# A change to a kernel

A Trainium2 kernel in raw Bass. Each change is traced through the code before it is run; then its result is given, and at the end why.

## The inputs

From the reference program:

~~~python
D_MODEL = 1024
BATCH = 1
SEQ = 512
DEPTH = 1
DEC_BATCH = 8
DEC_SEQ = 4
PAST_LEN = 4096
PAGE_SIZE = 128
SB_HEADS = 8
SB_HEAD_DIM = 64
SB_WIDTH = SB_HEADS * SB_HEAD_DIM
Q_BLOCK = 128
SB_BIAS_START = -2.0
RET_HEADS = 4
RET_QK_DIM = 128
RET_V_DIM = 256
RET_QK_WIDTH = RET_HEADS * RET_QK_DIM
RET_V_WIDTH = RET_HEADS * RET_V_DIM
RET_CHUNK = 128
ROPE_BASE = 10000.0
PEER_HEADS = 8
PEER_HALF = 128
PEER_QUERY_DIM = 2 * PEER_HALF
N_KEYS = 128
N_EXPERTS = N_KEYS * N_KEYS
PEER_TOPK = 16
PLE_DIM = 256
RMS_EPS = 1e-6
PROJ_SIZES = (SB_WIDTH, SB_WIDTH, SB_WIDTH, RET_QK_WIDTH, RET_QK_WIDTH, RET_V_WIDTH, RET_V_WIDTH, D_MODEL, D_MODEL)
PROJ_SPLITS = tuple(int(s) for s in np.cumsum(PROJ_SIZES)[:-1])
PROJ_WIDTH = int(sum(PROJ_SIZES))
kernel_name = "stickbreak_retention_peer_hybrid_step"
F32 = jnp.float32
~~~

The reference program's inputs, by name, type and shape:

~~~text
x_prompt: float32 [1, 512, 1024]
x_sample: float32 [8, 4, 1024]
cache_k: float32 [1, 320, 128, 8, 64]
cache_v: float32 [1, 320, 128, 8, 64]
state_ret: float32 [1, 8, 4, 128, 256]
page_table: int32 [8, 32]
p_prompt: float32 [1, 1, 512, 256]
p_sample: float32 [1, 8, 4, 256]
norm_mix_g: float32 [1, 1024]
w_in: float32 [1, 1024, 6656]
q_norm_g: float32 [1, 64]
k_norm_g: float32 [1, 64]
sb_bias: float32 [1, 8]
ret_norm_g: float32 [1, 4, 256]
w_a_up: float32 [1, 512, 1024]
w_b_up: float32 [1, 1024, 1024]
w_out: float32 [1, 1024, 1024]
norm_ffn_g: float32 [1, 1024]
peer_w_q: float32 [1, 1024, 2048]
peer_sub_keys: float32 [1, 8, 2, 128, 128]
peer_u: float32 [1, 16384, 1024]
peer_v: float32 [1, 16384, 1024]
norm_ple_g: float32 [1, 1024]
w_ple_gate: float32 [1, 1024, 1024]
w_ple: float32 [1, 256, 1024]
~~~

## The kernel

This version passes the check below. Parts that the changes do not touch are left out, as marked.

~~~python
from contextlib import ExitStack
import math
import concourse.bass as bass
from concourse import mybir
F32 = mybir.dt.float32
I32 = mybir.dt.int32
U32 = mybir.dt.uint32
ALU = mybir.AluOpType
ACT = mybir.ActivationFunctionType
AX = mybir.AxisListType
P = 128
D = 1024
DC = D // P
# ... lines 14 to 23 left out
PEER_H, TOPK, NKEY = 8, 16, 128
# ... lines 25 to 30 left out
SLOTS = PT * PEER_H + 2
def rows(t):
    return P if t < PT else NS
def const_layout():
    sizes = dict(ident=128, tri=128, ones=512, diag_mask=128, decay=RH * 128, q_decay=RH * 128,
# ... lines 36 to 46 left out
def const_array():
# ... lines 48 to 50 left out
    c["ident"][:] = np.eye(P)
# ... lines 52 to 117 left out
BLOCKS = [(0, range(0, 8)), (1, range(8, 16)), (2, range(16, 24)), (3, range(24, 32)), (PT, range(32, 34))]
BLOCK_OF = {i: k for k, (_, slots) in enumerate(BLOCKS) for i in slots}
LATE_IN = {t: g.no for g in GROUPS for t in g.late}
FIRST_SLOT = {t: slots[0] for t, slots in BLOCKS}
RING_AT = 5120
HREP_AT = RING_AT + TOPK * D
SA_AT = HREP_AT + 4 * D
SMALL_AT = SA_AT + 2048
XB_AT = SMALL_AT + 2944
ST_AT = XB_AT + D
KV_AT = ST_AT + RH * RV
W_AT = KV_AT + PT * D
# ... lines 130 to 134 left out
def memory_of(q):
    f, b, h = F_AT, KV_AT, HREP_AT
    if q == 0:
        return dict(hT=f, X0=h, JUNK0=h + 3072,
                    QT=f + 3328, QK=f + 4352, PARTS1=f + 5888, SQ=f + 6400, QG=f + 7424,
                    QTs=RING_AT + 15 * D, KTs=RING_AT + 15 * D + 128, Vs=RING_AT + 15 * D + 256,
# ... lines 141 to 160 left out
GATE_SLOT = {0: (15.0, 16.5), 1: (19.0, 20.5), 2: (27.0, 28.5), 3: (32.6, 33.1), PT: (33.3, 35.4)}
# ... lines 162 to 167 left out
SPANS = {0: (-2.0, -1.0), 1: (0.1, 13.9)}
def stage_times():
    out = {}
    for g in GROUPS:
        lo, hi = SPANS[g.no]
        total = sum(STAGE_LENGTH[g.no].values())
        at = 0.0
        for s, length in STAGE_LENGTH[g.no].items():
            out[g.no, s] = (lo + (hi - lo) * at / total, (hi - lo) * length / total / stage_units(g, s))
            at += length
    for t in GATE_ORDER:
        lo, hi = GATE_SLOT[t]
        out[t, "L"] = (lo, (hi - lo) / 7)
    lo, hi = out[0, "Q"][0] + 7.4 * out[0, "Q"][1], out[0, "K"][0] + 1.5 * out[0, "K"][1]
    out["decode"] = (lo, (hi - lo) / (DECODE_UNITS + 12))
    return out
STAGE_TIMES = stage_times()
def when(q, stage, unit):
    lo, one = STAGE_TIMES[q, stage]
    return lo + one * unit
def decode_when(unit):
    lo, one = STAGE_TIMES["decode"]
    return lo + one * unit
class Background:
    def __init__(self, *streams):
        self.streams = [[next(s, None), s] for s in streams]
    def until(self, s):
        while True:
            due = [x for x in self.streams if x[0] is not None and x[0] <= s]
            if not due:
                return
            first = min(due, key=lambda x: x[0])
            first[0] = next(first[1], None)
def bass_decoder_step(nc, ins, outs, consts):
    xd = nc.dram_tensor("x_after_mixer", (TOK, D), F32, kind="Internal").ap()
    h2d = nc.dram_tensor("h_for_experts", (TOK, D), F32, kind="Internal").ap()
    kd = nc.dram_tensor("turned_keys", (P, 2 * PEER_H * P), F32, kind="Internal").ap()
    md = nc.dram_tensor("sample_merge", (2, NS, D), F32, kind="Internal").ap()
    sd = nc.dram_tensor("second_tile_scores", (P, 2 * PEER_H * NKEY), F32, kind="Internal").ap()
    ctx = ExitStack()
    with ctx:
        arena = ctx.enter_context(nc.sbuf_tensor("arena", [P, END], F32))
        ps = ctx.enter_context(nc.psum_tensor("ps", [P, 8, 512], F32))
        def sem(name):
            return ctx.enter_context(nc.semaphore(name))
        def sems(name, n):
            return [sem(f"{name}{k}") for k in range(n)]
# ... lines 215 to 225 left out
        ident, eps, select = const("ident"), const("eps"), const("select")
# ... lines 227 to 239 left out
        nothing = small(2, len(STAGES) + 1)
# ... lines 241 to 255 left out
        ring = [mem(RING_AT + k * D, D) for k in range(TOPK)]
        HREP = mem(HREP_AT, 4, D)
        XB = mem(XB_AT, D)
        ST = mem(ST_AT, RH, RV)
        KT = [mem(KV_AT + D * t, HP, P) for t in range(PT)]
        V = [mem(KV_AT + D * t + 512, 512) for t in range(PT)]
        table = mem(RING_AT + 15 * D + 768, DECB * PAGES).bitcast(I32)
        SCORES_AT = {0: SA_AT, 1: SA_AT, 2: SB_AT, 3: SA_AT, PT: KV_AT + 3072}
        XBS, XLS = mem(KV_AT + 1024, D), mem(KV_AT + 2048, D)
        def slot_scores(i):
            t, slots = BLOCKS[BLOCK_OF[i]]
            return mem(SCORES_AT[t] + 256 * (i - slots[0]), 2, NKEY)
        done = {name: sem("done_" + name) for name in ("act", "dve")}
# ... lines 269 to 280 left out
        def act_done(act, k):
            act.activation(nothing[0:1, 0, k:k + 1], ident[0:1, 0:1], ACT.Copy).then_inc(done["act"], 1)
# ... lines 283 to 297 left out
        def pe_claims(pe, use):
# ... lines 299 to 301 left out
            return ps[:, b, :]
# ... lines 303 to 305 left out
        def wait_full(eng, use):
            eng.wait_ge(bank_full[use[0]], use[1] + 1)
            return ps[:, use[0], :]
# ... lines 309 to 315 left out
        own_step = {"dve": [sem("dve_step"), 0], "act": [sem("act_step"), 0]}
# ... lines 317 to 332 left out
        w_landed, w_piece_used = sems("w_landed", W_BUFS), sem("w_piece_used")
# ... lines 334 to 364 left out
        def project(pe, g, name, t, use, x, cs, nd=DC):
# ... lines 366 to 371 left out
        def sample_parts(pe, g, name, use, x, cs, nd=DC):
# ... lines 373 to 380 left out
        def keep_parts(act, parts, use, sum_before=None):
# ... lines 382 to 384 left out
            freed(act.activation(parts, bank, ACT.Copy), use)
# ... lines 386 to 456 left out
                    own = take(0), take(1), [[take(2), take(3)] for b in range(DECB)]
                plan[q, "T"] = work, *uses, own
            elif stage == "G":
                pr = Products(g, ["gb0", "gb1"], "projection", g.tiles, all_sampled(2))
                plan[q, "G"] = pr, [take_next(g, "turn") for _ in pr.order]
            elif stage == "M":
                plan[q, "M"] = Products(g, MERGE, "all", g.tiles, (0, 1, 2, 3, 4, 6) if g.sample else (5, 7))
            elif stage == "O":
                turned = {(t, k): take_next(g, "all") for t in g.late for k in range(2)}
                pr = Products(g, ["wo0", "wo1"], "all", g.tiles, (0, 1) if PT in g.late else ())
                plan[q, "O"] = turned, pr, {(t, k): take_next(g, "all") for t in g.late for k in range(2)}
            elif stage == "K":
                key_turn = [take(2 + k % 2) for k in range(4)] if g is FIRST else []
                q_items = [(c, t) for c in range(4) for t in g.late]
                q_use = [take(n % 2) for n in range(len(q_items))]
                t_use = [take(2) for _ in q_items]
                s_own = take(4) if PT in g.late else None
                s_use = [take(3) if t != PT else s_own for c, t in q_items]
                plan[q, "K"] = key_turn, q_items, q_use, t_use, s_use
                for n, (c, t) in enumerate(q_items):
                    w_last[q, f"wq{c}"] = q_use[n]
        for t in GATE_ORDER:
            if t != PT:
                plan[t, "L"] = dict(emb_turn=take(2), turn=[take(3), take(4)], gate=[take(0), take(1)], emb=[take(2), take(3)])
        plan[PT, "L"] = dict(emb_turn=take(2), emb=[take(3), take(4)], sum=[take(0), take(1)], turn=take(2),
                             part=[take(0), take(1)], gate=[take(2), take(0)])
        consts_in, ident_in, small_in = sem("consts_in"), sem("ident_in"), sem("small_in")
        x_in = sems("x_in", 3)
        n_root, n_xn = sem("n_root"), sem("n_normed")
        q_sq, q_sum, q_root, q_tok = sem("q_squares"), sem("q_sums"), sem("q_root"), sem("q_tokens")
        k_stored, v_stored = sems("k_stored", 3), sem("v_stored")
        a_logits, a_ln, a_soft, a_arg, a_weights = (
            sem("a_" + n) for n in ("logits", "ln", "softplus", "argument", "weights"))
        keys_in, values_in = sems("keys_in", 4), sems("values_in", 4)
        pages_listed = sem("d_pages_listed")
        q_parts, keys_turned = sem("d_query_parts"), sem("d_keys_turned")
        q_block, scores_done, zn_ln, an_arg, an_put = (
            sem("d_" + n) for n in ("q_block", "scores_done", "new_ln", "new_argument", "new_weights"))
        z_put, z_ln, total_put, arg_put = (sem("d_" + n) for n in ("logits", "ln", "total", "argument"))
        w_put, values_used, o_copied, o_kept = (sem("d_" + n) for n in ("weights", "values_used", "o_copied", "o_kept"))
        r_rot = sem("r_rotated")
        t_scores, t_q, t_k, t_state, t_root = (
            sem("t_" + n) for n in ("scores", "q_decayed", "k_decayed", "state", "root"))
        ts_masked, ts_k, ts_scores, ts_state = (sem("ts_" + n) for n in ("q_masked", "k_masked", "scores", "state"))
        state_in, state_out, ret_stored = sems("state_in", 2), sems("state_out", 2), sem("ret_stored")
        g_ready = sem("g_ready")
        m_product, m_merged, ms_stored, ms_in = (sem("m_" + n) for n in ("product", "merged", "sample_stored", "sample_in"))
        xo_in, gain_in = sem("xo_in"), sem("gain_in")
        o_added, o_root, o_h2, xd_stored, h2_stored = (
            sem("o_" + n) for n in ("added", "root", "h2", "x_stored", "h2_stored"))
        table_in = sem("table_in")
        kd_stored, sd_stored, sd_in = sem("kd_stored"), sem("second_scores_stored"), sem("second_scores_in")
        keys_loaded, k_sample = sem("peer_keys_in"), sem("peer_sample_scores")
        l_gate_in, l_emb_in, l_x_in, l_sum, l_root, l_inv, l_y, y_stored = (
            sem("l_" + n) for n in ("gate_weights", "emb_weights", "x_in", "sum", "root", "inverse", "y", "y_stored"))
        l_p_in = sems("l_p_in", 2)
# ... lines 513 to 518 stand in the diff
            pr, turn = plan[0, "Q"]
            return turn[[x[1:] for x in pr.turned(2)].index((c, PT))]
        def gated(t):
            return GATE_ORDER.index(t)
        def x_count(q, k):
            return sum(g.no <= q and g.n > k for g in GROUPS)
        k_store_no = [(g.no, m) for g in GROUPS for m, (n, c, t) in enumerate(plan[g.no, "Q"][0].turned(2)) if c == 1]
        def k_stores_done(eng, q, m, buf):
            n = sum(f % 3 == buf and (e, f) < (q, m) for e, f in k_store_no)
            if n:
                eng.wait_ge(k_stored[buf], 16 * n)
        def products(g):
            return [(n, c, t) for n, (c, t) in enumerate(plan[g.no, "M"].order) if c % 2]
        def product_no(g, c, t):
            return sum(len(products(e)) for e in GROUPS[:g.no]) + [x[1:] for x in products(g)].index((c, t)) + 1
        def area(g):
            a = memory_of(g.no)
            q_no, w, n, wl = g.no, g.width, g.n, g.late_width
            z = 1024 if q_no else 512
            shapes = dict(hT=(DC, w), X0=(n, D), JUNK0=(D,), QT=(HP, P * len(g.tiles)), QTs=(HP, NS), KTs=(HP, NS), Vs=(512,),
                          SQ=(2, 512), QG=(2, 512), QK=(3, 512), PARTS1=(512,), Z=(2, z), E=(2, z), oaT=(HP, P * len(g.tiles)),
                          QBT=(RH, w), KBT=(RH, w), SD=(2, P), QS=(2, P), KD=(2, P), KB=(n, 512), VB=(n, D),
                          RC=(2, 512), RS=(2, 512), QR=(n, 512), PARTS4=(512,), JUNK5=(RV,), SB=(2, RH, RV),
                          QM=(RH, DECB, NS), KM=(2, RH, P), QSs=(RH, NS), SDs=(RH, NS), OBT=(DC, w), GATE=(2, 512),
                          PARTS6=(512,), SG=(n, 512), SGA=(D,), M=(3, D), MTMP=(2, 512), PARTS7=(512,), MT=(DC, wl), H2=(len(g.late), D),
                          GAIN=(D,), hT2=(DC, wl), PARTS8=(512,), KEYS=(2 * PEER_H, P),
                          KEYT=(2 * PEER_H, P), QROW=(2, 512), QP=(2, 4, P))
            out = {name: mem(at, *shapes[name]) for name, at in a.items() if name != "X"}
            return dict(out, X=[mem(at, D) for at in a["X"]])
        AREA = [area(g) for g in GROUPS]
        KP = [[mem(RING_AT + D * (2 * k + a), 2, 512) for a in range(2)] for k in range(2)]
        KT_BUFS = 3
        KPT = mem(RING_AT + 4 * D, KT_BUFS, D)
        Qp = mem(RING_AT + (4 + KT_BUFS) * D, 2, 4, HP, NS)
        Zd, Ed, Cd = (mem(RING_AT + 8 * D + 512 * k, 512) for k in range(3))
        Ad, Qd = Ed, mem(RING_AT + 8 * D + 1536, 4, HP, NS)
        AdT = mem(RING_AT + 10 * D, 4, 2, 2, 32)
        Od = mem(RING_AT + 10 * D + 512, 512)
        VP = [[mem(RING_AT + D * (11 + 2 * k + a), 2, 512) for a in range(2)] for k in range(2)]
        QTs, KTs, Vs = (AREA[0][name] for name in ("QTs", "KTs", "Vs"))
        KIDX, VIDX = (mem(F_AT + 10072 + 128 * k, 2 * DECODE_UNITS).bitcast(I32) for k in range(2))
        page_row = mem(RING_AT + 8 * D, 2, 2 * DECODE_UNITS)
        def halves(i):
            return (1, 0) if i % 3 == 1 else (0, 1)
        def turn_no(i, a):
            return 2 * i + halves(i).index(a)
        WG = [mem(W_AT, DC, 512), mem(W_AT + 4096, DC, 512)]
        WE, XL, XT = mem(F_AT + 2048, 2, D), mem(F_AT + 4096, D), mem(F_AT + 5120, DC, P)
        GT, PBT, JUNKL = mem(F_AT + 6144, 2, 512), mem(F_AT + 7424, 2, P), mem(KV_AT, D)
        PB = [mem(F_AT + 7168, PLE), mem(F_AT + 7680, PLE)]
        PBS, PARTS9 = mem(F_AT + 7936, PLE), mem(KV_AT + 3072, 2, 512)
        def gated_x(t):
            return {PT - 1: XB, PT: XLS}.get(t, XL)
        def suffix_banks(t, hb):
            per = 512 // (hb * P)
            out, hi = [], t + 1
            while hi > 0:
                out.append(range(max(hi - per, 0), hi))
                hi -= per
            return out
        def turn_tile(pe, src, n, use, chunks):
            bank = pe_claims(pe, use)
            for k in range(chunks):
                last = pe.transpose(bank[:, k * P:k * P + n], src[0:n, k * P:(k + 1) * P], ident[0:n, 0:n])
# ... lines 583 to 624 left out
        def pe_attention(pe, g):
# ... lines 626 to 629 left out
            def scores(s):
                t, hb, h = g.attended[s]
                for odd in range(2):
                    bank = pe_claims(pe, score[s][odd])
                    for j in range(t + 1):
                        for k in range(odd, hb, 2):
                            hd, lo, at = h * hb + k, 64 * odd, (j * (hb // 2) + k // 2) * P
                            last = pe.matmul(bank[:, at:at + P], KT[j][lo:lo + 64, hd // 2, :], a["QT"][lo:lo + 64, hd // 2, g.at(t)],
# ... lines 638 to 651 left out
            def outputs(s):
# ... lines 653 to 655 left out
                for k in range(hb):
                    hd = h * hb + k
                    lo, at = 64 * (hd % 2), k // 2 * P
                    for j in range(t + 1):
                        w = (j * hb + k) * P
                        last = pe.matmul(bank[lo:lo + 64, at:at + P], V[j][:, hd * HD:(hd + 1) * HD], a["Z"][:, s % 2, w:w + P],
# ... lines 662 to 674 left out
        def pe_decode(pe):
            d = plan["decode"]
            def spread_queries():
# ... lines 678 to 680 left out
                for m in range(4):
                    for k in range(4):
                        last = pe.matmul(bank[32 * k:32 * k + 32, m * P:(m + 1) * P], ident[:, 32 * m:32 * m + 32],
                                         QTs.rearrange("p h n -> p (h n)"), start=True, stop=True)
                filled(last, use)
            def scores(p, r):
# ... lines 687 to 694 left out
                for m in range(4):
                    for hp in range(HP):
                        c = 4 * hp + m
                        last = pe.matmul(ps[32 * hp:32 * hp + 32, 6, r * P:(r + 1) * P].rearrange("p (j a i) -> p j a i", j=2, a=2),
# ... lines 699 to 709 left out
            def new_weights(b):
# ... lines 711 to 713 left out
                filled(pe.transpose(bank[0:NS, 0:NS], An[0:NS, :], ident[0:NS, 0:NS]), use)
# ... lines 715 to 722 left out
            def turn_weights(p):
# ... lines 724 to 726 left out
                own = ident.rearrange("p (h a s t) -> p s a h t", a=2, s=2, t=DECT)
# ... lines 728 to 734 left out
            def weigh_values(p, r):
                b, m = p // 2, p % 2
                i = 4 * p + r
                if r == 0:
                    wait_free(pe, d["weights", p])
                    if m == 0:
# ... lines 741 to 743 left out
                        pe.matmul(ps[0:NS, 7, :], AnT[0:NS, :], Vs[0:NS, :], start=True, stop=False, skip_group_check=True)
                for a in range(2):
                    pe.wait_ge(values_in[2 * (i % 2) + a], 16 * (i // 2 + 1))
                    for j in range(2):
                        k = 2 * a + j
                        last = pe.matmul(ps[32 * k:32 * k + 32, 7, :], AdT[:, r, j, a, :], VP[i % 2][a][:, j, :],
# ... lines 750 to 887 left out
        def pe_queries(pe, g):
# ... lines 889 to 891 left out
            for k in range(len(key_turn)):
# ... lines 893 to 897 left out
                for c in range(4):
                    last = pe.transpose(bank[:, c * P:(c + 1) * P], a["KEYS"][:, 4 * k + c, :], ident)
                filled(last, key_turn[k])
            def scores(n):
# ... lines 902 to 906 left out
                bank = pe_claims(pe, s_use[n]) if t != PT or c == 0 else ps[:, s_use[n][0], :]
# ... lines 908 to 943 left out
        def pe_turn_embedding(pe, t, src):
            u, n = plan[t, "L"], rows(t)
            bank = pe_claims(pe, u["emb_turn"])
            for c in range(2):
                last = pe.transpose(bank[:, c * P:c * P + n], src[0:n, c * P:(c + 1) * P], ident[0:n, 0:n])
            filled(last, u["emb_turn"])
        def pe_gating(pe, t):
# ... lines 951 to 956 left out
            if t == PT - 1:
                pe.wait_ge(x_added, 2 * BLOCK_OF[FIRST_SLOT[t]] + 2)
# ... lines 959 to 975 left out
        def pe_gating_sample(pe):
# ... lines 977 to 990 left out
            for c in range(DC):
                if c % 4 == 0:
                    pe.wait_ge(l_sum, c // 4 + 1)
                last = pe.transpose(bank[:, c * NS:(c + 1) * NS], XLS[0:NS, c * P:(c + 1) * P], ident[0:NS, 0:NS])
# ... lines 995 to 1024 left out
        def act_norm(act, g):
# ... lines 1026 to 1028 left out
            for i, t in enumerate(g.items):
# ... lines 1030 to 1036 left out
                act.activation(stat2[0:r, i:i + 1], stat[0:r, i:i + 1], ACT.Sqrt, bias=eps[0:r, :], scale=1.0 / D).then_inc(n_root, 1)
        def act_qkv(act, g):
# ... lines 1039 to 1054 left out
            def evacuate(m):
# ... lines 1056 to 1061 left out
                freed(act.activation(dst, bank, ACT.Copy, scale=(HD ** -0.5 if c == 0 else 1.0)), turn[m])
# ... lines 1063 to 1066 left out
            def keep_values(t):
                bank = wait_full(act, pr.use[2, t])
                freed(act.activation((V[t] if t != PT else a["Vs"])[0:rows(t), :], bank[0:rows(t), :], ACT.Copy), pr.use[2, t])
# ... lines 1070 to 1091 left out
        def act_attention(act, g):
# ... lines 1093 to 1109 left out
            def keep(s):
# ... lines 1111 to 1113 left out
                freed(act.activation(a["oaT"][:, h * k:(h + 1) * k, g.at(t)], src, ACT.Copy), out[s])
# ... lines 1115 to 1129 left out
        def act_decode(act):
            d = plan["decode"]
            def keep_queries():
                use = d["queries", 0]
                bank = wait_full(act, use)
                freed(act.activation(Qd.rearrange("p m h n -> p (m h n)"), bank, ACT.Copy), use)
# ... lines 1136 to 1153 left out
            def keep_new_weights(b):
# ... lines 1155 to 1158 left out
                freed(act.activation(AnT[0:NS, :], bank[0:NS, 0:NS], ACT.Copy), use)
# ... lines 1160 to 1165 left out
            def keep_weights(p):
# ... lines 1167 to 1170 left out
                freed(act.activation(AdT.rearrange("p r j a n -> p (r j a n)"), bank, ACT.Copy), use)
            def copy_output(b):
# ... lines 1173 to 1175 left out
                act.activation(Od, ps[:, 7, :], ACT.Copy).then_inc(o_copied, 1)
# ... lines 1177 to 1196 left out
        def act_rope(act, g):
# ... lines 1198 to 1201 left out
            def evacuate(m):
# ... lines 1203 to 1205 left out
                freed(act.activation(dst, bank, ACT.Copy, scale=(1.0 if c == 0 else RK ** -0.5)), turn[m])
            for x in range(len(pr.order) + 4):
# ... lines 1208 to 1213 left out
                if x < len(pr.order) and x not in number:
# ... lines 1215 to 1218 left out
                    freed(act.activation(dst, bank[0:rows(t), :], ACT.Copy), pr.use[c, t])
        def act_retention(act, g):
            q, a = g.no, AREA[g.no]
            work, sc, ob, st, own = plan[q, "T"]
            def k_decayed(m):
# ... lines 1224 to 1226 left out
                act.activation(a["KD"][:, m % 2, :], a["KB"][:, g.items.index(t), h * P:(h + 1) * P], ACT.Copy,
                               scale=const("k_decay")[:, h:h + 1]).then_inc(t_k, 1)
            squared = []
            def keep(src, r, i, h, use, last):
# ... lines 1231 to 1234 left out
                ins_ = act.activation(a["VB"][0:r, i, h * RV:(h + 1) * RV], src, ACT.Copy)
# ... lines 1236 to 1296 left out
        def act_output(act, g):
            q, a = g.no, AREA[g.no]
            turned, pr, turned2 = plan[q, "O"]
            def keep_turned(dst, uses, t):
                for k in range(2):
                    src = wait_full(act, uses[t, k]).rearrange("p (c n) -> p c n", c=4)[:, :, 0:rows(t)]
                    freed(act.activation(dst[:, 4 * k:4 * k + 4, g.late_at(t)], src, ACT.Copy), uses[t, k])
            def root(i):
# ... lines 1305 to 1308 left out
                act.activation(stat2[0:r, 8 + i:9 + i], stat[0:r, 8 + i:9 + i], ACT.Sqrt, bias=eps[0:r, :], scale=1.0 / D).then_inc(o_root, 1)
# ... lines 1310 to 1327 left out
        def act_queries(act, g):
            q, a = g.no, AREA[g.no]
            key_turn, items, q_use, t_use, s_use = plan[q, "K"]
            def keep_queries(n):
# ... lines 1332 to 1336 left out
                freed(act.activation(a["QROW"][0:r, n % 2, :], bank[0:r, :], ACT.Copy), q_use[n])
            def keep_turned(n):
# ... lines 1339 to 1347 left out
                freed(act.activation(a["QP"][:, n % 2, :, 0:rows(t)], src, ACT.Copy), t_use[n])
# ... lines 1349 to 1353 left out
            def keep_scores(n):
# ... lines 1355 to 1357 left out
                if t == 3:
                    act.wait_ge(soft_put, FIRST_SLOT[1] + 2 * c + 2)
                bank = wait_full(act, s_use[n])
                freed(act.activation(score_place(n), bank, ACT.Copy), s_use[n])
            for k in range(len(key_turn)):
# ... lines 1363 to 1365 left out
                freed(act.activation(a["KEYT"][:, 4 * k:4 * k + 4, :], bank.rearrange("p (c n) -> p c n", c=4), ACT.Copy), key_turn[k])
# ... lines 1367 to 1383 left out
        def act_keep_embedding(act, t):
# ... lines 1385 to 1387 left out
            freed(act.activation(PBT[:, :, 0:n], src, ACT.Copy), u["emb_turn"])
        def act_root(act, x, n):
            link_act(act, act.activation(JUNKL[0:n, :], x[0:n, :], ACT.Square, accum_out=stat[0:n, 72:73]))
            exp_table[0] = False
            act.activation(stat2[0:n, 72:73], stat[0:n, 72:73], ACT.Sqrt, bias=eps[0:n, :], scale=1.0 / D).then_inc(l_root, 1)
        def act_gating(act, t):
# ... lines 1394 to 1398 left out
            if t == PT - 1:
                act.wait_ge(x_added, 2 * BLOCK_OF[FIRST_SLOT[t]] + 2)
# ... lines 1401 to 1404 left out
            for k in range(2):
                bank = wait_full(act, u["turn"][k])
                for c in range(4):
                    last = act.activation(XT[:, 4 * k + c, 0:n], bank[:, c * P:c * P + n], ACT.Copy, scale=ple_gain[:, 4 * k + c:4 * k + c + 1])
# ... lines 1409 to 1420 left out
        def act_gating_sample(act):
# ... lines 1422 to 1427 left out
            for k in range(2):
                yield when(PT, "L", 3.5 + 0.25 * k)
                bank = wait_full(act, u["part"][k])
                freed(act.activation(PARTS9[:, k, :], bank, ACT.Copy), u["part"][k])
# ... lines 1432 to 1576 left out
        def dve_decode(dve):
# ... lines 1578 to 1611 left out
            def logits(p):
# ... lines 1613 to 1615 left out
                dve.tensor_scalar(Zd.rearrange("p (r i j) -> p r i j", r=4, j=2), ps[:, 6, :].rearrange("p (r j i) -> p r i j", r=4, j=2),
# ... lines 1617 to 1900 left out
        def v_landed(i):
            return 16 * min(2 * i + 3, 2 * SLOTS)
        def first_of(i):
            return i == BLOCKS[BLOCK_OF[i]][1][0]
        def last_of(i):
            return i == BLOCKS[BLOCK_OF[i]][1][-1]
        def dve_topk(dve, i):
            p, s = i % 2, slot_scores(i)
            def step(ins_, wait=True):
                n = marked("dve", ins_)
                if wait:
                    dve.wait_ge(own_step["dve"][0], n)
            if BLOCK_OF[i] == 0:
                wait_free(dve, plan[0, "K"][4][2 * (i // 2)])
            elif BLOCK_OF[i] == 1 and first_of(i):
                dve.wait_ge(sd_in, 16)
            elif first_of(i):
                past(dve, "act", LATE_IN[BLOCKS[BLOCK_OF[i]][0]], "K")
            for c in range(2):
                step(dve.max(MV[:, c, 0:8], s[:, c, :]), c == 1)
            for c in range(2):
                step(dve.max_index(MI[:, c, 0:8], MV[:, c, 0:8], s[:, c, :]), False)
                step(dve.match_replace(SR[:, c, :], MV[:, c, 0:8], s[:, c, :], GONE), c == 1)
            for c in range(2):
                step(dve.max(MV[:, c, 8:16], SR[:, c, :]), c == 1)
            for c in range(2):
                step(dve.max_index(MI[:, c, 8:16], MV[:, c, 8:16], SR[:, c, :]), False)
            step(dve.tensor_tensor(CAND, MV[:, 0, :].unsqueeze(2).to_broadcast([P, TOPK, TOPK]),
                                   MV[:, 1:2, :].to_broadcast([P, TOPK, TOPK]), ALU.add))
            cand = CAND.rearrange("p a b -> p (a b)")
            step(dve.max(TOP[:, 0:8], cand))
            step(dve.max_index(POS[:, 0:8], TOP[:, 0:8], cand), False)
            step(dve.tensor_scalar(NEGM[:, p:p + 1], TOP[:, 0:1], -1.0, None, ALU.mult), False)
            step(dve.match_replace(CANDR, TOP[:, 0:8], cand, GONE))
            step(dve.max(TOP[:, 8:16], CANDR))
            dve.sem_inc(soft_put, 1)
            step(dve.max_index(POS[:, 8:16], TOP[:, 8:16], CANDR), False)
            step(dve.tensor_copy(MIF, MI))
            step(dve.tensor_scalar(PH[:, 0, :], POS, 4, None, ALU.logical_shift_right), False)
            step(dve.tensor_scalar(PH[:, 1, :], POS, 15, None, ALU.bitwise_and))
            step(dve.tensor_copy(PF, PH))
            ranks = PF.rearrange("p c k -> p (c k)").unsqueeze(2).to_broadcast([P, 2 * TOPK, TOPK])
            iota = const("iota").unsqueeze(1).to_broadcast([P, 2 * TOPK, TOPK])
            step(dve.tensor_tensor(OH.rearrange("p c k j -> p (c k) j"), ranks, iota, ALU.is_equal))
            step(dve.tensor_tensor(OH, OH, MIF.unsqueeze(2).to_broadcast([P, 2, TOPK, TOPK]), ALU.mult))
            step(dve.tensor_reduce(E12.rearrange("p c k -> p (c k)"), OH.rearrange("p c k j -> p (c k) j"), AX.X, ALU.add))
            if i >= 2:
                dve.wait_ge(idx_full, i - 1)
            step(dve.scalar_tensor_tensor(out=EG[:, p, 0, :], in0=E12[:, 0, :], scalar=float(NKEY), in1=E12[:, 1, :], op0=ALU.mult, op1=ALU.add))
        def dve_topk_end(dve, i):
            p = i % 2
            dve.wait_ge(exp_put, i + 1)
            link(dve, dve.reciprocal(RSUM[:, p:p + 1], SUM[:, p:p + 1]))
            dve.tensor_scalar(EG[:, p, 1, :], G16[:, p, :], RSUM[:, p:p + 1], None, ALU.mult).then_inc(eg_put, 1)
        def dve_dots(dve, i, between):
            p, blk = i % 2, BLOCK_OF[i]
# ... lines 1957 to 1963 stand in the diff
        def dve_weights(dve, i):
            p = i % 2
            def step(ins_):
                link(dve, ins_)
            x = A16[:, p, :]
            dve.wait_ge(u_used, i * 16 + 16)
            step(dve.tensor_tensor(A2_, x, x, ALU.mult))
            step(dve.tensor_scalar(A3_, A2_, GELU_A, 1.0, ALU.mult, ALU.add))
            step(dve.tensor_tensor(A2_, A3_, x, ALU.mult))
            dve.tensor_scalar(A4_, A2_, -50.0, None, ALU.max).then_inc(cube_put, 1)
            dve.wait_ge(idx_put, 2 * i + 2)
            step(dve.tensor_tensor(AG, x, GP[:, p, :], ALU.mult))
        def dve_weights_end(dve, i):
            p = i % 2
            def step(ins_):
                link(dve, ins_)
            dve.wait_ge(gelu_exp, i + 1)
            step(dve.tensor_scalar(R1_, EX, 1.0, None, ALU.add))
            step(dve.reciprocal(EX, R1_))
            step(dve.tensor_tensor(W16, AG, EX, ALU.mult))
            if i >= 2:
                dve.wait_ge(v_used, 4 * (i - 1))
            dve.tensor_tensor(DG[:, p, :, :], select.unsqueeze(1).to_broadcast([P, TOPK, 32]),
                              W16.unsqueeze(2).to_broadcast([P, TOPK, 32]), ALU.mult).then_inc(dg_put, 1)
        def dve_add(dve, i):
            blk = BLOCK_OF[i]
            dve.wait_ge(v_used, 4 * i + 4)
            if blk < PT:
                dve.wait_ge(xb_in, 16 * (blk + 1))
            for n in range(2):
                bank, cs = ps[:, V_SUM + n, :], slice(n * 512, (n + 1) * 512)
                if blk == PT:
                    dve.tensor_copy(XBS[:, cs], bank).then_inc(x_added, 1)
                else:
                    dve.tensor_tensor(XB[:, cs], XB[:, cs], bank, ALU.add).then_inc(x_added, 1)
        def pe_turn_index(pe, i):
            p = i % 2
            pe.wait_ge(eg_put, i + 1)
            if i:
                pe.wait_ge(idx_put, 2 * i)
            else:
                wait_free(pe, *plan["decode"].values())
            for g in range(4):
                for b in range(4):
                    last = pe.matmul(ps[32 * b:32 * b + 32, 5, g * 8:g * 8 + 8], ident[:, 32 * g:32 * g + 32],
                                     EG[:, p, :, 4 * b:4 * b + 4], start=True, stop=True)
            last.then_inc(idx_full, 1)
        def act_keep_index(act, i):
            p = i % 2
            act.wait_ge(idx_full, i + 1)
            src = ps[:, 5, 0:32].rearrange("p (g c a) -> p g c a", g=4, c=2)
            act.activation(IDX[:, i % 3, :].rearrange("p (g a) -> p g a", g=4), src[:, :, 0, :], ACT.Copy).then_inc(idx_put, 1)
            act.activation(GP[:, p, :].rearrange("p (g a) -> p g a", g=4), src[:, :, 1, :], ACT.Copy).then_inc(idx_put, 1)
        def act_softmax(act, i):
            p = i % 2
            act.wait_ge(soft_put, i + 1)
            want_exp(act)
            act.activation(G16[:, p, :], TOP, ACT.Exp, bias=NEGM[:, p:p + 1], accum_out=SUM[:, p:p + 1]).then_inc(exp_put, 1)
        def act_gelu(act, i):
            act.wait_ge(cube_put, i + 1)
            want_exp(act)
            act.activation(EX, A4_, ACT.Exp, scale=-2.0 * GELU_C).then_inc(gelu_exp, 1)
        def pe_weigh(pe, i, a):
            p = i % 2
            if a == 0:
                pe.wait_ge(dg_put, i + 1)
                if first_of(i) and BLOCK_OF[i]:
                    pe.wait_ge(x_added, 2 * BLOCK_OF[i])
            for g in range(4):
                pe.wait_ge(row_in[4 * a + g], v_landed(i))
            for n in range(2):
                for g in range(4):
                    last = pe.matmul(ps[32 * g:32 * g + 32, V_SUM + n, :], DG[:, p, 4 * g + a, :],
# ... lines 2037 to 2045 stand in the diff
                                    ).then_inc(row_in[j], 16)
        SMALL_LOADS = 8
        with nc.Block() as block:
            @block.tensor
            def _(pe):
                mixer = Background(pe_mixer(pe), pe_decode(pe))
                mixer.until(when(0, "K", 3.2))
                pe_turn_index(pe, 0)
                mixer.until(when(0, "K", 4.2))
                pe_turn_index(pe, 1)
                for i in range(SLOTS):
                    if i:
# ... lines 2058 to 2069 stand in the diff
            @block.sync
            def _(sp):
                def x_rows(t):
                    return ins["x_prompt"][0, t * P:(t + 1) * P, :] if t != PT else ins["x_sample"].rearrange("b t d -> (b t) d")
                def drained(q, stage, *who):
                    for name in who:
                        past(sp, name, q, stage)
                def load_x(g):
                    for i, t in enumerate(g.items):
                        sp.dma_start(AREA[g.no]["X0"][0:rows(t), i, :], x_rows(t)).then_inc(x_in[i], 16)
                def load_gain(g):
                    r = rows(g.late[0])
                    sp.dma_start(AREA[g.no]["GAIN"][0:r, :], ins["norm_ffn_g"].to_broadcast([r, D])).then_inc(gain_in, 16)
                def load_late_x(g):
                    for i, t in enumerate(g.late):
                        sp.dma_start(AREA[g.no]["X"][i][0:rows(t), :], x_rows(t)).then_inc(xo_in, 16)
                def load_keys(g):
                    a = AREA[g.no]
                    if g.no == 0:
                        sp.dma_start(a["KEYS"], ins["peer_sub_keys"][0].rearrange("h c n d -> n (h c) d")).then_inc(keys_loaded, 16)
                    else:
                        sp.wait_ge(kd_stored, 16)
                        sp.dma_start(a["KEYT"].rearrange("p c n -> p (c n)"), kd).then_inc(keys_loaded, 16)
                def store_keys(g):
                    wait_free(sp, *plan[g.no, "K"][0])
                    sp.dma_start(kd, AREA[g.no]["KEYT"].rearrange("p c n -> p (c n)")).then_inc(kd_stored, 16)
                def store_late(g):
                    a, pr = AREA[g.no], plan[g.no, "O"][1]
                    for i, t in enumerate(g.late):
                        sp.wait_ge(o_added, 2 * g.l0 + pr.place[1, t] + 1)
                        sp.dma_start(xd[t * P:t * P + rows(t), :], a["X"][i][0:rows(t), :]).then_inc(xd_stored, 16)
                    for i, t in enumerate(g.late):
                        sp.wait_ge(o_h2, g.l0 + i + 1)
                        sp.dma_start(h2d[t * P:t * P + rows(t), :], a["H2"][0:rows(t), i, :]).then_inc(h2_stored, 16)
                def load_state(b):
                    sp.dma_start(AREA[0]["SB"][:, b % 2, :, :], ins["state_ret"][0, b].rearrange("h d e -> d h e")).then_inc(state_in[b % 2], 16)
                def states():
                    for b in range(DECB):
                        sp.wait_ge(ts_state, RH * (b + 1))
                        sp.dma_start(outs["ret_sample"][0, b].rearrange("h d e -> d h e"), AREA[0]["SB"][:, b % 2, :, :]).then_inc(state_out[b % 2], 16)
                        if b + 2 < DECB:
                            sp.wait_ge(state_out[b % 2], 16 * (b // 2 + 1))
                            load_state(b + 2)
                load_x(FIRST)
                with nc.allow_non_contiguous_dma(reason="small constants"):
                    at_, n_ = CONST_AT["ident"]
                    sp.dma_start(arena[:, at_:at_ + n_], consts[:, at_:at_ + n_]).then_inc(ident_in, 16)
                    at_ = CONST_AT["pair"][0]
                    sp.dma_start(arena[:, at_:CONST_N], consts[:, at_:CONST_N]).then_inc(ident_in, 16)
                    sp.dma_start(table, ins["page_table"].rearrange("b n -> (b n)").rearrange("(a n) -> a n", a=1)
                                 .to_broadcast([P, DECB * PAGES])).then_inc(table_in, 16)
                load_weights(sp, 0, "qa", 0)
                with nc.allow_non_contiguous_dma(reason="small parameters"):
                    sp.dma_start(mix_gain, ins["norm_mix_g"][0].rearrange("(c p) -> p c", p=P)).then_inc(small_in, 16)
                    sp.dma_start(ple_gain, ins["norm_ple_g"][0].rearrange("(c p) -> p c", p=P)).then_inc(small_in, 16)
# ... lines 2125 to 2220 left out
            def _(pool):
# ... lines 2222 to 2253 left out
                pool.wait_ge(idx_put, 2)
                for j, (g, a) in enumerate(U_ORDER):
                    gather(pool, u_rows, 0, j, g, a)
                pool.wait_ge(idx_put, 4)
# ... lines 2258 to 2260 left out
                for i in range(SLOTS):
                    ends = last_of(i + 1) if i + 2 < SLOTS else False
                    if ends:
                        t = BLOCKS[BLOCK_OF[i + 1] + 1][0]
                        pool.wait_ge(h2_stored, 16 * GROUPS[LATE_IN[t]].ln)
                    for j, (g, a) in enumerate(V_ORDER):
                        if i + 1 < SLOTS:
# ... lines 2268 to 2273 left out
                    if i + 2 < SLOTS:
                        pool.wait_ge(idx_put, 2 * (i + 2) + 2)
                        for j, (g, a) in enumerate(U_ORDER):
                            if j % 4 == 0:
                                pool.wait_ge(v_used, 4 * i + j // 4 + 1)
                            gather(pool, u_rows, i + 2, j, g, a)
            @block.vector
            def _(dve):
                dve_list_pages(dve)
                mixer = Background(dve_mixer(dve), dve_decode(dve))
                mixer.until(when(0, "K", 2.0))
                dve_topk(dve, 0)
                mixer.until(when(0, "K", 2.95))
                dve_topk_end(dve, 0)
                dve_topk(dve, 1)
                mixer.until(when(0, "K", 4.0))
                dve_topk_end(dve, 1)
                mixer.until(-0.9)
                dve_dots(dve, 0, lambda j: None)
                for i in range(SLOTS):
                    def between(j):
                        mixer.until(i + 0.2 + 0.04 * j)
                        if j == 9 and i and last_of(i - 1):
                            dve_add(dve, i - 1)
                        if j == 4:
                            dve_weights_end(dve, i)
                            if i + 2 < SLOTS:
                                dve_topk_end(dve, i + 2)
                    mixer.until(i)
                    dve_weights(dve, i)
                    if i + 2 < SLOTS:
                        mixer.until(i + 0.05)
                        dve_topk(dve, i + 2)
                    if i + 1 < SLOTS:
                        dve_dots(dve, i + 1, between)
                dve_weights_end(dve, SLOTS - 1)
                mixer.until(SLOTS - 0.05)
                dve_add(dve, SLOTS - 1)
                mixer.until(SLOTS + 1)
            @block.scalar
            def _(act):
                def load_xb(t):
                    act.dma_start(XB, xd[t * P:(t + 1) * P, :]).then_inc(xb_in, 16)
                mixer = Background(act_mixer(act), act_decode(act))
                mixer.until(when(0, "K", 2.9))
                act_softmax(act, 0)
                mixer.until(when(0, "K", 3.3))
                act_keep_index(act, 0)
                mixer.until(when(0, "K", 3.95))
                act_softmax(act, 1)
                mixer.until(when(0, "K", 4.3))
                act_keep_index(act, 1)
                for i in range(SLOTS):
                    t = BLOCKS[BLOCK_OF[i]][0]
                    mixer.until(i)
                    act_gelu(act, i)
                    if i + 2 < SLOTS:
                        mixer.until(i + 0.05)
                        act_softmax(act, i + 2)
# ... lines 2333 to 2338 stand in the diff
                        e = BLOCKS[BLOCK_OF[i - 1]][0]
# ... lines 2340 to 2345 stand in the diff
                            act.wait_ge(xb_stored, 16 * t)
                        else:
                            past(act, "pe", 0, "K")
                        act.wait_ge(xd_stored, 16 * GROUPS[LATE_IN[t]].ln)
                        load_xb(t)
                mixer.until(SLOTS + 1)
_INS = ["x_prompt", "x_sample", "cache_k", "cache_v", "state_ret", "page_table", "p_prompt", "p_sample",
        "norm_mix_g", "w_in", "q_norm_g", "k_norm_g", "sb_bias", "ret_norm_g", "w_a_up", "w_b_up", "w_out",
        "norm_ffn_g", "peer_w_q", "peer_sub_keys", "peer_u", "peer_v", "norm_ple_g", "w_ple_gate", "w_ple"]
_OUTS = [("y_prompt", (1, SEQ, D)), ("y_sample", (DECB, DECT, D)),
         ("k_prompt", (1, 1, SEQ, H, HD)), ("v_prompt", (1, 1, SEQ, H, HD)), ("ret_prompt", (1, 1, RH, RK, RV)),
         ("k_sample", (1, DECB, DECT, H, HD)), ("v_sample", (1, DECB, DECT, H, HD)), ("ret_sample", (1, DECB, RH, RK, RV))]
def kernel(**inputs):
    import numpy as _np
    import concourse.bacc as _bacc
    from concourse import mybir as _mybir
    from concourse.bass_utils import run_bass_kernel_spmd as _run
    nc = _bacc.Bacc("TRN2", target_bir_lowering=False, num_devices=1)
    arrays, ins, outs = {}, {}, {}
    for name in _INS:
        a = _np.ascontiguousarray(inputs[name])
        arrays[f"in_{name}_dram"] = a
        ins[name] = nc.dram_tensor(f"in_{name}_dram", a.shape, _mybir.dt.from_np(a.dtype), kind="ExternalInput").ap()
    c = const_array()
    arrays["in_consts_dram"] = c
    consts = nc.dram_tensor("in_consts_dram", c.shape, _mybir.dt.from_np(c.dtype), kind="ExternalInput").ap()
    for name, shape in _OUTS:
        outs[name] = nc.dram_tensor(f"out_{name}_dram", shape, _mybir.dt.float32, kind="ExternalOutput").ap()
    bass_decoder_step(nc, ins, outs, consts)
    r = _run(nc, [arrays], core_ids=[0])
    return tuple(r.results[0][f"out_{name}_dram"] for name, _ in _OUTS)
~~~

## The check

Each version is built for the chip and then run in the instruction-level simulator with its race detector on. The run must end, and the outputs must be finite and agree with the reference within bounds. A version can fail by a data race, a semaphore race, a deadlock, NaN or inf, wrong values, a read of memory that it has not written, or a refusal by the build. The simulator fills memory that was never written with NaN and refuses most reads of bytes that still belong to an earlier tile.

## Change 1, to the kernel above

~~~diff
--- before.py
+++ after.py
@@ -513,6 +513,7 @@
         row_in, hrep_in = sems("row_in", TOPK), sems("h_rows_in", 4)
         eg_put, idx_full, idx_put, dg_put, u_used, v_used, x_added, xb_in, xb_stored = (
             sem("e_" + n) for n in ("picked", "index_turned", "index", "weights", "u_used", "v_used", "x_added", "x_in", "x_stored"))
+        hrep_full, hrep_kept = sem("h_rows_spread"), sem("h_rows_kept")
         soft_put, exp_put, cube_put, gelu_exp = (
             sem("e_" + n) for n in ("top", "softmax_exp", "gelu_argument", "gelu_exp"))
         def sample_turned(c):
@@ -1957,7 +1958,10 @@
             for j, (g, a) in enumerate(U_ORDER):
                 between(j)
                 if j % 4 == 0 and first_of(i):
-                    dve.wait_ge(hrep_in[g], 64 * (blk + 1))
+                    if blk:
+                        dve.wait_ge(hrep_kept, spread_no(blk, g, len(SPREAD) - 1) + 1)
+                    else:
+                        dve.wait_ge(hrep_in[g], 64)
                 dve.wait_ge(row_in[j], u_landed(i))
                 dve.tensor_tensor_reduce(ring[j], ring[j], HREP[:, g, :], 1.0, 0.0, ALU.mult, ALU.add,
                                          A16[:, p, 4 * g + a:4 * g + a + 1]).then_inc(u_used, 1)
@@ -2037,9 +2041,28 @@
                                      ring[4 * a + g][:, n * 512:(n + 1) * 512], start=(first_of(i) and a == 0),
                                      stop=(last_of(i) and a == 3), skip_group_check=True)
             last.then_inc(v_used, 1)
+        SPREAD = [(0, 344), (344, 688), (688, D)]
+        def spread_no(blk, g, k):
+            return ((blk - 1) * 4 + g) * len(SPREAD) + k
+        def pe_spread_h(pe, blk, g):
+            pe.wait_ge(hrep_in[g], 64 + 16 * blk)
+            for k, (lo, hi) in enumerate(SPREAD):
+                n = spread_no(blk, g, k)
+                if n:
+                    pe.wait_ge(hrep_kept, n)
+                for b in range(4):
+                    last = pe.matmul(ps[32 * b:32 * b + 32, 5, 32:32 + hi - lo], ident[0:32, 0:32], HREP[0:32, g, lo:hi],
+                                     start=True, stop=True)
+                last.then_inc(hrep_full, 1)
+        def act_keep_h(act, blk, g):
+            for k, (lo, hi) in enumerate(SPREAD):
+                act.wait_ge(hrep_full, spread_no(blk, g, k) + 1)
+                act.activation(HREP[:, g, lo:hi], ps[:, 5, 32:32 + hi - lo], ACT.Copy).then_inc(hrep_kept, 1)
+        def block_after(i):
+            return BLOCK_OF[i + 1] + 1 if 0 <= i and i + 2 < SLOTS and last_of(i + 1) else 0
         def load_h_rows(pool, t, g):
             src = h2d[t * P + 32 * g:t * P + 32 * g + 32, :] if t != PT else h2d[SEQ:TOK, :]
-            for b in range(4):
+            for b in range(1 if BLOCK_OF[FIRST_SLOT[t]] else 4):
                 pool.dma_start(HREP[32 * b:32 * b + 32, g, :], src).then_inc(hrep_in[g], 16)
         def gather(pool, table, i, j, g, a):
             pool.indirect_dma_start(ring[j], None, table, bass.IndirectOffsetOnAxis(ap=IDX[:, i % 3, 4 * g + a:4 * g + a + 1], axis=0)
@@ -2058,12 +2081,16 @@
                         for a in (2, 3):
                             mixer.until(i - 0.2 + 0.15 * a)
                             pe_weigh(pe, i - 1, a)
+                            if block_after(i - 1):
+                                pe_spread_h(pe, block_after(i - 1), a)
                     if i + 2 < SLOTS:
                         mixer.until(i + 0.45)
                         pe_turn_index(pe, i + 2)
                     for a in (0, 1):
                         mixer.until(i + 0.7 + 0.15 * a)
                         pe_weigh(pe, i, a)
+                        if block_after(i):
+                            pe_spread_h(pe, block_after(i), a)
                 for a in (2, 3):
                     pe_weigh(pe, SLOTS - 1, a)
                 mixer.until(SLOTS + 1)
@@ -2333,6 +2360,10 @@
                         if i + 2 == FIRST_SLOT[1] - 1:
                             act.wait_ge(sd_stored, 16)
                             act.dma_start(mem(SA_AT, 2 * PEER_H * NKEY), sd).then_inc(sd_in, 16)
+                        if block_after(i - 1):
+                            for g in (2, 3):
+                                mixer.until(i - 0.18 + 0.15 * g)
+                                act_keep_h(act, block_after(i - 1), g)
                         mixer.until(i + 0.45)
                         act_keep_index(act, i + 2)
                     if i and last_of(i - 1) and BLOCK_OF[i - 1] < PT - 1:
@@ -2340,6 +2371,10 @@
                         mixer.until(i + 0.65)
                         act.wait_ge(x_added, 2 * BLOCK_OF[i - 1] + 2)
                         act.dma_start(xd[e * P:(e + 1) * P, :], XB).then_inc(xb_stored, 16)
+                    if block_after(i):
+                        for g in (0, 1):
+                            mixer.until(i + 0.72 + 0.15 * g)
+                            act_keep_h(act, block_after(i), g)
                     if t != PT and i == BLOCKS[BLOCK_OF[i]][1][0] + 2:
                         mixer.until(i + 0.7)
                         if t:
~~~

### Trace

1. The hunks, in order.
- Adds semaphores `hrep_full` and `hrep_kept`.
- `dve_dots`: at the first slot of a block, block 0 keeps `hrep_in[g] >= 64`; later blocks wait for `hrep_kept`.
- Adds `SPREAD`, `spread_no`, `pe_spread_h`, `act_keep_h` and `block_after`. These touch PSUM bank 5, columns 32 and up, and `HREP`.
- `load_h_rows`: one DMA into partitions 0:32 for later blocks, where there were four.
- PE loop: a spread after `pe_weigh(i-1, 2/3)` and after `pe_weigh(i, 0/1)`.
- ACT loop: keeps g=2,3 before `act_keep_index(act, i + 2)`, and g=0,1 later in the slot.

2. When does it run? `block_after(i)` needs `last_of(i + 1)` and `i + 2 < SLOTS` (34). It is nonzero at i=6 (1), 14 (2), 22 (3) and 30 (4). At i=32, `i + 2` is 34, so it gives 0. At i=-1 the condition is tested before `BLOCK_OF` is indexed. PE spreads g=0,1 in iteration 6 and g=2,3 in iteration 7, and ACT keeps them in that same order.

3. Counts. `hrep_in[g]` gets 4·16 = 64 from block 0, then 16 per block. PE waits for 80, 96, 112 and 128, which is the full total each time, so one late DMA cannot be mistaken for another. `spread_no(1,0,0)` is 0, so there is no wait; `spread_no(1,3,2)` is 11; `spread_no(4,3,2)` is 47. DVE waits for 3, 6, 9 and 12 in block 1 and for 48 at the last g. Each piece adds one to both semaphores, so the totals match.

4. Shapes and operands. Pieces are 344, 344 and 336 columns wide and end at 376, 376 and 368 of 512, inside one bank. The stationary operand `ident[0:32, 0:32]` and the moving `HREP[0:32, g, lo:hi]` both start at partition 0. Outputs start at 0, 32, 64 and 96, a legal set of column tiles. The product is an identity copy of the 32 rows into each quadrant. ACT reads fp32 PSUM and writes fp32 SBUF, which is legal.

5. Are partitions 32:128 of `HREP` written before DVE reads them? `act_keep_h` writes all 128 partitions in three column pieces, and DVE waits for the third. Partitions 0:32 are rewritten in place. PE reads columns lo:hi in four matmuls, and `hrep_full` rides on the last; matmuls complete in program order. Piece k+1 reads other columns. That closes.

6. Does ACT overwrite rows that the previous block still needs? ACT follows `hrep_full`, which follows the h DMA. The gate of that DMA against `u_used` is in left-out lines; this change leaves it alone, and ACT inherits it transitively. The block 4 source `h2d[SEQ:TOK, :]` has 32 rows, so the single load fits.

7. Deadlock at the boundary? Iteration 7 of DVE: `dve_dots(8)` waits at j=0 for `hrep_kept` 3, from iteration 6 of ACT. `between(4)` runs `dve_topk_end(dve, 9)` before the g=1 wait. ACT's g=2,3 keeps come after `act_softmax(9)` and before `act_keep_index(9)`. PE's g=2,3 spreads come after `pe_weigh(6, 2/3)` and before `pe_turn_index(9)`. Neither side needs the index of slot 9, so no cycle forms here. Pool's u gathers for slot 8 need `v_used`, which the weighs supply.

8. Could background work close a cycle? PE enters spread 0 at 6.70 and its second piece needs ACT, which first runs mixer items up to 6.72. An ACT item there that needs a PE item between 6.70 and 6.72 would stick. The mixer's units are left out, so this stays open and is not a finding.

9. Bank 5 has a second user. `pe_turn_index` writes columns 0:32 of all four quadrants, and `act_keep_index` reads `ps[:, 5, 0:32]`. The new columns begin at 32, so bytes are disjoint. The Trainium skill's PSUM page says that disjoint columns do not help: two engines in the same bank and quadrant at once collide, so guards must be by bank × quadrant. Is each PE write to bank 5 ordered with each ACT read of it?

10. First pair: spread 0 against `act_keep_index(8)`. PE in iteration 6 runs `pe_turn_index(8)`, then `pe_weigh(6, 0)`, then spread 0. The turn increments `idx_full` to 9 and ACT starts two reads, which end with `idx_put` 18. Before its first piece spread 0 waits only for `hrep_in[0] >= 80`; n is 0, so there is no other wait. `pe_weigh(6, 0)` waits for `dg_put` 7, from `dve_weights_end(6)`, and for `row_in` of slot 6's values. Neither printed wait carries `idx_put` 18. Pool's `pool.wait_ge(idx_put, 2 * (i + 2) + 2)` comes after the value gathers of that iteration. So the read is ordered only by the duration of the weigh matmuls. The same holds at i=14, where the wait is for `hrep_kept` 12, an old value.

11. Second pair: `pe_turn_index(9)` against the last keep of g=3. Piece 2 of spread 3 puts `hrep_full` at 12. PE then waits for `eg_put` 10 and `idx_put` 18. `eg_put` 10 comes from `between(4)` in `dve_dots(8)`, which has passed only `hrep_kept >= 3`, and it needs `exp_put` 10, from a softmax ahead of ACT's keeps. `idx_put` 18 is from iteration 6. Nothing waits for `hrep_kept` 12, so PE may write columns 0:32 of bank 5 while ACT reads 32:368 in the same quadrants.

12. Is the overlap certain in time? Not by these lines: eight weighing matmuls lie between the first pair, and `eg_put` may come late in the second. The missing edge itself is certain on every schedule. Before the change, `pe.wait_ge(idx_put, 2 * i)` ordered every use of bank 5.

13. Flags: each new matmul has `start=True`, which clears bits of the whole bank in its quadrants, but no accumulation lives in bank 5 and the data stays. Values come out right.

14. Weighing: counts, shapes, copies and the dot waits hold. What remains is bank 5 shared by PE writes and ACT reads with no edge in two places, met first around slot 6. A detector that looks at banks should report it; one that compares bytes only would let it pass. The forecast is a PSUM bank race, with real doubt.

Verdict before the run: it fails with a data race (chance of passing: 42 in 100).

### Result

The version failed with a data race.

~~~text
PsumBankConflict: PSUM bank conflict (core 0): PE WRITE(ps) and the earlier Activation READ(ps) both use PSUM bank 5, partitions 0-31, and nothing orders them: the earlier instruction is Activation instruction #456 and engine PE is only synchronized with Activation instructions through #452.
Prior Instruction I-19473 : ACT Activation out=[dt.float32@arena_set+29360:[[53208, 128], [1, 16]]] in=[dt.float32@ps_set+2564:[[4096, 128], [8, 4], [1, 4]], 0, 1, 0] func=ActivationFunctionType.Copy  update:S[e_index]++1
Current Instruction I-4638 :  PE Matmult wait:S[h_rows_in0]>=80 out=[dt.float32@ps_set+2592:[[4096, 32], [1, 344]]] in=[dt.float32@arena_set+21504:[[53208, 32], [1, 344]], dt.float32@arena_set:[[53208, 32], [1, 32]]] start_tensor_calc=True stop_tensor_calc=True tile_size=(32, 32) tile_position=(0, 0) 
~~~

## Trying a fix

Step 10 found it: `h_rows_in0` at 80 admits the first matmul of `pe_spread_h`, while Activation #456, the `GP` read at bank 5 column 4, is unordered; PE knows only #452. It needs `idx_put` 18. Step 11's reverse pair needs `hrep_kept` 12 before `pe_turn_index(9)`.

~~~diff
--- before.py
+++ after.py
@@ -2006,4 +2006,6 @@
             if i:
                 pe.wait_ge(idx_put, 2 * i)
+                if BLOCK_OF[i] and first_of(i - 1):
+                    pe.wait_ge(hrep_kept, spread_no(BLOCK_OF[i], 3, len(SPREAD) - 1) + 1)
             else:
                 wait_free(pe, *plan["decode"].values())
@@ -2047,4 +2049,5 @@
         def pe_spread_h(pe, blk, g):
             pe.wait_ge(hrep_in[g], 64 + 16 * blk)
+            pe.wait_ge(idx_put, 2 * BLOCKS[blk][1][0] + 2)
             for k, (lo, hi) in enumerate(SPREAD):
                 n = spread_no(blk, g, k)
~~~

The spreads wait for `idx_put` 18, 34, 50 and 66; the next turns wait for `hrep_kept` 12, 24, 36 and 48. Both directions on bank 5 are then ordered at all four boundaries. ACT issues each awaited keep before its next `act_keep_index`, so the printed order closes no cycle. The remaining risk is step 8: background items between 6.70 and 6.72 may deadlock PE and ACT, which the early race could have hidden. Chance of passing: 77 in 100.

The patched version passed the check.

The pass confirms that the two waits together leave no race the check sees, and that step 8's feared deadlock does not occur in the simulator; the patched version was not run on a chip. The patch cures the fault and keeps the whole change, giving up only the overlap of bank 5's two uses. The wait in `pe_turn_index` answers a pair that no run reported, and neither hunk was tested alone.

## Why change 1 failed

The deciding rule is the Trainium skill's, on its PSUM page: two engines' accesses to one bank and quadrant have to be ordered, whatever the columns. Before the change, `pe.wait_ge(idx_put, 2 * i)` stood between each later turn's write and the reads of the turn before it. The spreads gave the bank a second writer and reader outside that wait.

A chip is exposed too: the hardware does not arbitrate, so an overlap raises `PSUM_COLLISION` and can return wrong reads. Eight weighing matmuls lie on PE between the turn's writes and the first spread, and whether the overlap occurs on a chip was not tested.

The trace in hindsight. The forecast of a PSUM bank race was right, and step 10 decided it.

Step 11: "Nothing waits for `hrep_kept` 12" is false as worded. DVE waits for 12 before g=3 of block 1, and PE does before spread 0 of block 2. What lacks the wait is `pe_turn_index(9)`.

Step 12: "ordered every use of bank 5" is false for slot 0, which takes `wait_free` in the `else` branch.

Step 8 rested on left-out mixer units; the patched version keeps the spread times and ran to its end, which settles that doubt in the simulator. Step 6 rested on a left-out gate, and that pass shows no race there.

To carry over. When a PSUM bank gets a further use, check in each quadrant that every two accesses by different engines, of the old use and the new, are ordered by a wait or a chain of waits, whichever of the uses comes first; disjoint columns do not replace that order.
